# A change to a kernel

A Trainium2 kernel in raw Bass. Each change is traced through the code before it is run; then its result is given, and at the end why.

## The inputs

From the reference program:

~~~python
D_MODEL = 1024
BATCH = 1
SEQ = 256
DEPTH = 1
N_MEM = 256
EPS = 1e-6
GLA_HEADS = 4
GLA_DK = D_MODEL // 16
GLA_DV = D_MODEL // 8
GLA_RANK = 16
GLA_GATE_NORMALIZER = 16.0
GLA_CHUNK = 64
MOBA_HEADS = 4
MOBA_DH = D_MODEL // 16
MOBA_BLOCK = 256
MOBA_TOPK = 3
MOBA_QBLOCK = 128
MEM_HEADS = 4
MEM_DH = D_MODEL // 16
GLA_QK_W = GLA_HEADS * GLA_DK
GLA_V_W = GLA_HEADS * GLA_DV
MOBA_W = MOBA_HEADS * MOBA_DH
MEM_W = MEM_HEADS * MEM_DH
D_MIX = GLA_V_W + MOBA_W + MEM_W
IN_SPLITS = (GLA_QK_W, GLA_QK_W, GLA_V_W, GLA_V_W, GLA_RANK, MOBA_W, MOBA_W, MOBA_W, MEM_W)
D_IN = sum(IN_SPLITS)
N_GROUPS = 4
EXPERTS_PER_GROUP = 8
N_EXPERTS = N_GROUPS * EXPERTS_PER_GROUP
MOE_TOPK = 2
MOE_FF = D_MODEL // 2
MOE_BLOCK = 128
DEPTH_2 = 2
N_MIXERS = 2
N_ATTN_LAYERS = (DEPTH_2 + 1) // 2
N_SSM_LAYERS = DEPTH_2 // 2
HEAD_DIM = 64
N_HEADS = D_MODEL // (2 * HEAD_DIM)
Q_BLOCK = 128
REL_BUCKETS = 32
REL_MAX_DIST = 128
GROUP_CH = 16
GROUPS = D_MODEL // GROUP_CH
SSM_STATE = 64
def setup_inputs(seed=0):
    out = dict(first_inputs(seed))
    for name, value in second_inputs(seed + 1).items():
        if name != "x":
            out[name + "_2"] = value
    return out
def setup_inputs(seed=0):
    import zlib
    import numpy as np
    out = dict(_drawn_inputs(seed))
    spreads = {}
    factors = {'mem_norm_g': 8.0,
     'gla_out_norm_g': 22.44,
     'moba_q_norm_g': 31.181,
     'moba_k_norm_g': 27.407,
     'mem_q_norm_g': 8.0,
     'mem_k_norm_g': 8.0,
     'b_router_group': 51.615,
     'b_router_expert': 24.718,
     'ssm_lam_re_2': 200.0,
     'ssm_c_re_2': 123.528,
     'ssm_c_im_2': 124.536,
     'ssm_b_glu_2': 64.0,
     'b_gla_gk': 3.259,
     'ffn_norm_g': 7.601,
     'attn_subln_g_2': 43.768,
     'ssm_lam_im_2': 33.328,
     'ssm_log_dt_2': 37.248,
     'ssm_b_re_2': 45.736,
     'ssm_b_im_2': 45.584,
     'norm_g_2': 8.0,
     'attn_lam_2': 8.0,
     'rel_bias_2': 5.897,
     'ple_w_gate_2': 3.753}
    for name, (base, spread) in spreads.items():
        noise = np.random.default_rng([zlib.crc32(name.encode()), seed]).standard_normal(out[name].shape)
        drawn = base * np.exp(spread * noise) if base else spread * noise
        out[name] = jnp.asarray(drawn.astype(out[name].dtype))
    for name, factor in factors.items():
        out[name] = (out[name] * factor).astype(out[name].dtype)
    return out
~~~

## The kernel

This version passes the check below. Parts that the changes do not touch are left out, as marked.

~~~python
import math
from collections import namedtuple
from contextlib import ExitStack
import numpy as np
import concourse.bass as bass
from concourse import mybir
F32 = mybir.dt.float32
U32 = mybir.dt.uint32
I32 = mybir.dt.int32
F32R = mybir.dt.float32r
ALU = mybir.AluOpType
ACT = mybir.ActivationFunctionType
AX = mybir.AxisListType
T = 256
# ... lines 15 to 17 left out
SCR = 23500
# ... lines 19 to 47 left out
    def up(self):
        self.n += 1
        return 1
class Order:
    def __init__(self):
        self.place = {}
    def then(self, *names):
        for name in names:
            assert name not in self.place, name
            self.place[name] = len(self.place)
    def __call__(self, *name):
        return self.place[name if len(name) > 1 else name[0]]
class Scr:
    def __init__(self, t, size, at=0):
        self.t, self.size, self.at = t, size, at
    def get(self, *shape):
        n = int(np.prod(shape))
        ap = self.t[:, self.at:self.at + n]
        self.at += n
        assert self.at <= self.size, self.at
        if len(shape) == 2:
            ap = ap.rearrange("p (a b) -> p a b", a=shape[0])
        elif len(shape) == 3:
# ... lines 71 to 83 stand in the diff
).split()
Sems = namedtuple("Sems", SIGNALS)
MUL, ADD, SUB, MAX, MIN = ALU.mult, ALU.add, ALU.subtract, ALU.max, ALU.min
# ... lines 87 to 91 left out
def program(nc, A, out):
    with ExitStack() as ctx:
        def sb(name, shape, dt=F32):
            return ctx.enter_context(nc.sbuf_tensor(name, shape, dt))
# ... lines 96 to 98 left out
        xT = sb("xT", [128, 8, T])
        hT = sb("hT", [128, 8, T])
        sq = sb("sq", [128, 8, T])
        small = sb("small", [128, NSC])
        cst = sb("cst", [128, NCC])
        rstd = sb("rstd", [128, 2, 2 * T])
        flag = sb("flag", [1, 1], I32)
        acc = ctx.enter_context(nc.psum_tensor("acc", [128, 4, 512], F32))
        wkt = [ctx.enter_context(nc.psum_tensor(f"wk{i}", [128, 512], F32)) for i in range(4)]
        acc3 = acc[:, :, :].rearrange("p b (h t) -> p (b h) t", t=T)
        def area(n, *tensors):
            with ExitStack() as c:
                return [c.enter_context(nc.sbuf_tensor(f"{name}{n}", shape, dt)) for name, shape, dt in tensors]
# ... lines 112 to 114 left out
        def cs(name, a=0, b=None):
            x, y = CCOL[name]
            return cst[:, x + a:(y if b is None else x + b)]
        def ng(i, g):
            return sm("norm_g", (i * 8 + g) * 8, (i * 8 + g + 1) * 8)
        def bc(ap, n):
            return ap.rearrange("p (o t) -> p o t", o=1).broadcast_to([128, n, ap.shape[-1]])
        def acc_tile(k):
            return acc[:, k // 2, (k % 2) * T:(k % 2 + 1) * T]
        def pair(b):
            return b[:, :].rearrange("p (a t) -> p a t", a=2)
        def by_k(w, n=8):
            return w.rearrange("p (k n) -> p k n", k=n)
# ... lines 128 to 133 left out
        V, C, G = Own(s.vec), Own(s.scl), Own(s.gps)
        K = Order()
        norms = Order()
# ... lines 137 to 145 stand in the diff
            n = len(units)
            units[name] = (n, src, ncols)
            gone[n] = after if isinstance(after, list) else [after]
        def tile(name):
            n, _, ncols = units[name]
            return ring[:, n % NSLOT, 0:ncols]
# ... lines 152 to 154 left out
        def bank_in(e, k):
            if k >= 4:
                e.wait_ge(freed[k % 4], k // 4)
            return wkt[k % 4]
        def bank_out(e, k):
            e.wait_ge(s.filled, k + 1)
# ... lines 161 to 175 stand in the diff
            e.wait_ge(s.sq, squares(name) + 1)
            b = bank_in(e, k)
            for i, g in enumerate(groups):
                for j in g:
                    m = e.matmul(b[:, i * T:(i + 1) * T], ones, sq[:, j, :], start=j == g[0], stop=j == g[-1])
            m.then_inc(s.filled, 1)
        def root(e, name, n=1):
            k = K("norm", name)
            b = bank_out(e, k)
            e.activation(rstd[:, norms(name) % 2, 0:n * T], b[:, 0:n * T], ACT.Sqrt, bias=cs("eps")).then_inc(freed[k % 4], 1)
        def inverse(e, name, n=1):
            bank_read(e, K("norm", name))
            row = rstd[:, norms(name) % 2, 0:n * T]
            e.reciprocal(row, row).then_inc(s.vec, V.up())
            e.wait_ge(s.vec, V.n)
            return [row[:, i * T:(i + 1) * T] for i in range(n)]
# ... lines 192 to 208 stand in the diff
            b = bank_in(e, k)
            for i in range(8):
                m = e.matmul(b[:, 0:256], lhs[:, i, q * 128:(q + 1) * 128], w[:, i, :], start=i == 0, stop=i == 7)
            m.then_inc(s.filled, 1)
        scr1, = area("_mix", ("scr", [128, SCR], F32))
        S1 = Scr(scr1, SCR)
        mix = S1.get(8, T)
# ... lines 216 to 252 left out
        for x, src, u in (("mbq", "u_in", 6), ("mbk", "u_in", 7)):
# ... lines 254 to 258 left out
        for x, src, u in (("mq", "u_in", 8), ("mk", "u_mem", 0)):
# ... lines 260 to 267 left out
        def attend_pe(e, a):
            for pr in range(2):
                bo = acc[:, pr, 0:T]
                for j in range(2):
# ... lines 272 to 281 left out
                    for kt in range(2):
                        for q in range(2):
                            m = e.transpose(b[:, kt * T + q * 128:kt * T + (q + 1) * 128], Sb[h % 3][:, q, kt * 128:(kt + 1) * 128],
                                            cs("ident"))
# ... lines 286 to 292 stand in the diff
        def attend_dve(e, a, bias):
            for h in range(4):
                S, t = Sb[h % 3], st[h % 3]
                b3 = pair(bank_out(e, K("S", a, h)))
                if bias is None:
                    e.tensor_scalar(S, b3, 0.125, None, MUL).then_inc(freed[K("S", a, h) % 4], 1)
# ... lines 299 to 388 left out
        def mixer_pe(e):
            e.wait_ge(s.ld_cst, 16)
            e.wait_ge(s.ld_small, 16)
            sums(e, "mem", cs("onesD"), [range(8)])
# ... lines 393 to 399 stand in the diff
            m.then_inc(s.filled, 1)
# ... lines 401 to 479 left out
        def mixer_dve(e):
            e.wait_ge(s.ld_cst, 16)
            e.wait_ge(s.ld_small, 16)
            e.memset(qz, 0.0).then_inc(s.vec, V.up())
            e.memset(ATm, 0.0).then_inc(s.vec, V.up())
# ... lines 485 to 491 stand in the diff
                m = e.tensor_scalar(cum[:, j, :], b[:, j * T:(j + 1) * T], sm("b_gk", j, j + 1), 0.0, ADD, MIN)
            m.then_inc(s.gl_in, 1)
            e.wait_ge(s.gl, 1)
            e.tensor_tensor(gl, cum, gl, SUB).then_inc(s.vec, V.up())
# ... lines 496 to 556 left out
            for q in range(2):
                b = bank_out(e, K("mv", q))
                for h in range(4):
                    o = 64 * (h % 2)
# ... lines 561 to 568 stand in the diff
        scr2, WS, Xp, MH, gtail, shift = area(
# ... lines 570 to 572 left out
        L = S2.get(2, 36)
# ... lines 574 to 586 left out
        gm, goh, gex, gsum = R[:, :, 0:1], R[:, :, 1:5], R[:, :, 5:9], R[:, :, 9:10]
# ... lines 588 to 594 stand in the diff
# ... lines 595 to 648 left out
        def down_pe(e, u):
# ... lines 650 to 652 left out
            for t in range(2):
# ... lines 654 to 656 left out
                for hf in range(2):
                    for z in range(2):
                        m = e.matmul(wkt[2 + hf][:, :], MH[:, u % 2, t, :], w[:, z, hf * 512:(hf + 1) * 512],
# ... lines 660 to 668 stand in the diff
                for k in range(8):
                    m = e.matmul(b[:, q * 36:(q + 1) * 36], hT[:, k, q * 128:(q + 1) * 128], wr[:, k, :], start=k == 0, stop=k == 7)
            m.then_inc(s.filled, 1)
# ... lines 672 to 788 left out
        def y_tail(e, x, hf):
# ... lines 790 to 793 left out
            e.activation(ysm[x // 2 % 2][hi, hf * 512:(hf + 1) * 512], wkt[2 + hf][lo, :], ACT.Copy).then_inc(s.m_yl, 1)
        def y_add(e, x, hf):
            hi, _ = side(2 * x)
            y = ysm[x // 2 % 2][hi, hf * 512:(hf + 1) * 512]
# ... lines 798 to 805 stand in the diff
# ... lines 806 to 968 left out
        def late_sp(e):
            e.wait_ge(s.flag, 1)
            v = e.value_load(flag[0:1, 0:1])
            with e.If(v != 0):
# ... lines 973 to 979 stand in the diff
                    e.dma_start(b_tile(n), A["u_moe"][n]).then_inc(b_landed[(n + branch_at) % NSLOT], 16)
                e.wait_ge(s.b_end, 1)
        def late_pe(e):
# ... lines 983 to 991 left out
# ... lines 992 to 998 stand in the diff
# ... lines 999 to 1018 left out
        def late_act(e):
            e.wait_ge(s.flag, 1)
            v = e.value_load(flag[0:1, 0:1])
            with e.If(v != 0):
                for f in range(NU):
# ... lines 1024 to 1027 left out
                    if f % 4 == 0:
# ... lines 1029 to 1032 left out
                        e.activation(cb[x % 2], b[:, 0:T], ACT.Copy).then_inc(b_freed[row_use(x) % 4], 1)
                e.wait_ge(s.b_end, 1)
        def late_dve(e):
# ... lines 1036 to 1042 stand in the diff
                    x = f // 4
                    if f % 4 == 0:
                        if x >= 2:
                            e.wait_ge(s.b_filled, row_use(x - 2) + 1)
                        e.tensor_copy(GT_[x % 2][0:32, 0:128], cs("ident", x, x + 1)[0:32, :].broadcast_to([32, 128])).then_inc(s.b_pick, 1)
# ... lines 1048 to 1057 left out
                e.wait_ge(s.b_dn, NU)
# ... lines 1059 to 1066 stand in the diff
            norms.then(("ffn", c))
# ... lines 1068 to 1071 left out
            K.then(("norm", ("ffn_out", c)))
# ... lines 1073 to 1103 stand in the diff
                e.activation(DN[:, f % 3, 0, :], w[:, 2048:3072], ACT.Copy).then_inc(s.f_dh, 1)
            else:
# ... lines 1106 to 1134 stand in the diff
                e.wait_ge(s.f_g, n + 1)
# ... lines 1136 to 1138 left out
                    e.wait_ge(s.f_dn, c * (NF - 1) + f - 1)
# ... lines 1140 to 1150 stand in the diff
                e.wait_ge(s.f_dl, n + 1)
# ... lines 1152 to 1158 left out
            k_ = K("norm", ("ffn", c))
            bsq = bank_in(e, k_)
            for f in range(NF):
# ... lines 1162 to 1164 left out
                for k in range(8):
                    if f == 0:
                        e.wait_ge(s.f_xs, 8 * c + k + 1)
                        m = e.matmul(bsq[:, 0:T], cs("onesD"), sq[:, k, :], start=k == 0, stop=k == 7)
                        if k == 7:
                            m.then_inc(s.filled, 1)
# ... lines 1171 to 1193 stand in the diff
                if f == 0:
                    row, = inverse(e, ("ffn", c))
# ... lines 1196 to 1202 left out
                e.tensor_tensor(U_, b[:, T:2 * T], row, MUL).then_inc(freed[k % 4], 1)
# ... lines 1204 to 1206 left out
                e.wait_ge(s.f_hh, n + 1)
# ... lines 1208 to 1279 stand in the diff
        o2 = S3.get(8, T)
# ... lines 1281 to 1285 left out
        lm = [S3.get(2), S3.get(2)]
# ... lines 1287 to 1293 stand in the diff
                load(("qk", u), A["u_qkv"][u], 2048, (s.filled, K("qk", u) + 1))
# ... lines 1295 to 1302 left out
            for c in range(4):
                load(("o", c), A["u_o"][c], 2048, (s.o2, c + 1))
# ... lines 1305 to 1313 stand in the diff
            e.wait_ge(s.lamt, 1)
# ... lines 1315 to 1326 left out
            for h in range(8):
# ... lines 1328 to 1350 left out
                e.activation(o2[:, h, :], b[:, 0:T], ACT.Copy).then_inc(freed[k % 4], 1)
            for p in range(4):
                bank_read(e, K("O2", 2 * p + 1))
                square(e, ("o2", p), o2[:, 2 * p:2 * p + 2, :], 2)
# ... lines 1355 to 1371 stand in the diff
                    token_major(e, K("V", c, q), by_k(tile(("V", c))), hT, q)
# ... lines 1373 to 1403 left out
            for c in range(4):
                arrived(e, ("o", c))
                w = by_k(tile(("o", c)))
                for k in range(8):
                    for d in range(2 * c, 2 * c + 2):
# ... lines 1409 to 1418 stand in the diff
            lv = sm("lamv").rearrange("p (a b n) -> p a b n", a=2, b=2)
            e.tensor_tensor(lamt, lv[:, :, 0, :], lv[:, :, 1, :], MUL).then_inc(s.vec, V.up())
            e.wait_ge(s.vec, V.n)
            e.tensor_reduce(lam[:, 0:2], lamt, AX.X, ADD).then_inc(s.lamt, 1)
# ... lines 1423 to 1452 left out
            e.tensor_scalar(g, g, 1.0 - (0.8 - 0.6), None, MUL).then_inc(s.vec, V.up())
            e.wait_ge(s.vec, V.n)
            for p in range(4):
                rows = inverse(e, ("o2", p), 2)
# ... lines 1457 to 1467 stand in the diff
        Cre, Cim, Cx, Cy = (S4.get(32, 32) for _ in range(4))
        th, nn, tmpa = ([S4.get(T) for _ in range(2)] for _ in range(3))
        tab = [S4.get(2, T) for _ in range(3)]
        pr, pq, ww = ([S4.get(2, T) for _ in range(2)] for _ in range(3))
        md = [S4.get(4, T) for _ in range(3)]
        zz = S4.get(8, T)
# ... lines 1474 to 1487 stand in the diff
            e.activation(tmp, f, ACT.Abs).then_inc(s.scl, C.up())
            e.activation(s_out, f, ACT.Sin, scale=TWO_PI * (1 - 1e-7))
            e.wait_ge(s.scl, C.n)
            e.activation(c_out, tmp, ACT.Sin, scale=-TWO_PI, bias=cs("halfpi")).then_inc(done, 1)
        def tables_act(e, i):
            if i >= 3:
                e.wait_ge(s.W, i - 2)
# ... lines 1495 to 1505 stand in the diff
            e.wait_ge(s.fr, 1)
# ... lines 1507 to 1511 left out
            for u in range(4):
# ... lines 1513 to 1515 left out
                    bank_read(e, K("val", u - 1))
# ... lines 1517 to 1525 stand in the diff
            for a, Bt in enumerate((Bre, Bim)):
# ... lines 1527 to 1536 stand in the diff
            e.wait_ge(s.ssB, 1)
            for i in range(NS):
# ... lines 1539 to 1542 left out
                dst = acc[rr, k // 2, (k % 2) * T:(k % 2 + 1) * T]
# ... lines 1544 to 1547 left out
            for u in range(4):
                arrived(e, ("gate", u))
# ... lines 1550 to 1556 stand in the diff
                e.wait_ge(s.vec, V.n)
            def tables(i):
                ph, th_, nn_ = phi[:, i:i + 1], th[i % 2], nn[i % 2]
                own(e.tensor_scalar(nn_, cs("tvec"), ph, MAGIC, MUL, ADD))
                own(e.tensor_scalar(nn_, nn_, MAGIC, None, SUB))
# ... lines 1562 to 1569 stand in the diff
            e.wait_ge(s.rx, 1)
# ... lines 1571 to 1628 left out
            for u in range(4):
# ... lines 1630 to 1632 left out
                for j in range(2):
                    c = 2 * u + j
# ... lines 1635 to 1647 stand in the diff
# ... lines 1648 to 1686 left out
        def _(e):
# ... lines 1688 to 1695 left out
# ... lines 1696 to 1704 stand in the diff
# ... lines 1705 to 1715 left out
        def _(e):
# ... lines 1717 to 1727 left out
    K, N = w.shape
    return np.ascontiguousarray(w.reshape(K // 128, 128, N).transpose(1, 0, 2).reshape(128, -1))
def _glu_units(wg, wu, wd):
    n, _, F = wg.shape
# ... lines 1732 to 1739 left out
    gu = np.stack([w.reshape(n, 8, 128, 2, 256).transpose(0, 3, 2, 1, 4) for w in (wg, wu)], 4)
    gu = gu.reshape(2 * n, 128, 4096)
    dn = wd.reshape(n, 2, 2, 128, 1024).transpose(0, 1, 3, 2, 4).reshape(2 * n, 128, 2048)
# ... lines 1743 to 1804 left out
    a["u_ple"] = np.stack([c([_ktile(f["ple_w_gate_2"][i][:, h:h + 256]),
                              _ktile(f["ple_w_proj_2"][i][:, h:h + 256])], 1)
                           for i in range(2) for h in range(0, 1024, 256)])
# ... lines 1808 to 1837 left out
        src = f[k][0].reshape(8, 4, 2, 64, 16).transpose(0, 1, 2, 4, 3)
# ... lines 1839 to 1843 left out
        src = f[k][0].reshape(32, 2, 16, 64).transpose(0, 1, 3, 2)
# ... lines 1845 to 1849 left out
def kernel(**inputs):
# ... lines 1851 to 1856 left out
    arrays, A = {}, {}
    for name, a in lay.items():
        arrays[f"in_{name}"] = a
        A[name] = nc.dram_tensor(f"in_{name}", a.shape, _mybir.dt.from_np(a.dtype), kind="ExternalInput").ap()
    for name in ("sBre", "sBim"):
        A[name] = A[name].rearrange("p (a b) -> p a b", a=8)
    for name in ("sCre", "sCim"):
        A[name] = A[name].rearrange("p (a b) -> p a b", a=32)
    A["mbias"] = A["mbias"].rearrange("p (a b) -> p a b", a=4)
    A["rscratch"] = nc.dram_tensor("rscratch", (16, 512), F32, kind="Internal").ap()
# ... lines 1867 to 1871 left out
~~~

## The check

Each version is built for the chip and then run in the instruction-level simulator with its race detector on. The run must end, and the outputs must be finite and agree with the reference within bounds. A version can fail by a data race, a semaphore race, a deadlock, NaN or inf, wrong values, a read of memory that it has not written, or a refusal by the build. The simulator fills memory that was never written with NaN and refuses most reads of bytes that still belong to an earlier tile.

## Change 1, to the kernel above

~~~diff
--- before.py
+++ after.py
@@ -71,13 +71,13 @@
             ap = ap.rearrange("p (a b c) -> p a b c", a=shape[0], b=shape[1])
         return ap
 SIGNALS = (
-    "ld_x ld_cst ld_small ld_mem ld_mb ld_p ld_ssm fin x_out vec scl gps fence "
-    "filled acc_full acc_free sq sqk h x_new "
+    "ld_x ld_cst ld_small ld_mem ld_mb ld_p ld_ssm fin vec scl gps left_pe left_act left_dve left_pool "
+    "filled acc_full acc_free sq sqk gk h x_new "
     "E gl_in gl cum expN glc expE mixed vz S P attn "
     "logits gex gexd e2 e2d M flag late h2 sel m_hi m_lo m_used m_gl m_fold m_sil m_act m_tr m_mh m_mhl "
     "m_yl m_y m_gat m_xh m_xl m_gt m_G m_comb m_shift "
     "f_gh f_gl f_dh f_dl f_xh f_xl f_xs f_g f_s f_p f_hh f_hl f_dn f_as "
-    "sig ple "
+    "ple_y "
     "rvec rv lamt lame zq q2 kf V S2 P2 o2 o2n "
     "dtx tB rx fr sn ssB tab th md W drive y_ gelu "
     "b_filled b_cT b_pick b_row b_sil b_hid b_dn b_end"
@@ -137,9 +137,18 @@
         squares = Order()
         fulls = Order()
         fulls.then("gla", ("att", 0, 0), ("att", 0, 1), ("att", 1, 0), ("att", 1, 1), *[("ffn", c) for c in range(4)])
-        accs = Order()
-        accs.then("gla", ("att", 0, 0), ("att", 0, 1), ("att", 1, 0), ("att", 1, 1), "mix", "moe", ("ffn", 0), "o",
-                  ("ffn", 1), ("ple", 0), ("ffn", 2), "ssm", ("ffn", 3), ("ple", 1))
+        x_at = Order()
+        x_at.then("mix", ("ffn", 0), "o", ("ffn", 1), ("ple", 0), ("ffn", 2), "ssm", ("ffn", 3), ("ple", 1))
+        sq_at = Order()
+        sq_at.then("ffn", ("ffn_out", 0), "qkv", "o_out", ("ffn_out", 1), ("ple", 0), ("ple_out", 0), ("ffn_out", 2), "ssm", "z",
+                   ("ffn_out", 3), ("ple", 1), ("ple_out", 1))
+        g_at = Order()
+        g_at.then(("ffn_out", 0), "o_out", ("ffn_out", 1), ("ple_out", 0), ("ffn_out", 2), "z", ("ffn_out", 3), ("ple_out", 1))
+        gave = {"moe": (s.x_new, 4), ("ffn", 0): (s.acc_free, 6)}
+        for n, name in enumerate((("att", 0, 0), ("att", 0, 1), ("att", 1, 0), ("att", 1, 1), "mix")):
+            gave[name] = (s.acc_free, n + 1)
+        for n, name in enumerate(("o", ("ffn", 1), ("ple", 0), ("ffn", 2), "ssm", ("ffn", 3), ("ple", 1))):
+            gave[name] = (s.gk, 4 * n + 4)
         units = {}
         gone = {}
         def load(name, src, ncols, after):
@@ -161,15 +170,22 @@
             return wkt[k % 4]
         def bank_read(e, k):
             e.wait_ge(freed[k % 4], k // 4 + 1)
-        def acc_in(e, *name):
-            if accs(*name):
-                e.wait_ge(s.acc_free, accs(*name))
+        def acc_in(e, name):
+            if name in gave:
+                e.wait_ge(*gave[name])
         def acc_out(e, *name):
             e.wait_ge(s.acc_full, fulls(*name) + 1)
+        def leave(e):
+            e.drain().then_inc({nc.tensor: s.left_pe, nc.scalar: s.left_act, nc.vector: s.left_dve, nc.gpsimd: s.left_pool}[e], 1)
+        def enter(e, n):
+            for x in (s.left_pe, s.left_act, s.left_dve, s.left_pool):
+                e.wait_ge(x, n)
         def fence(e, n):
-            e.drain().then_inc(s.fence, 1)
-            e.wait_ge(s.fence, 4 * n)
+            leave(e)
+            enter(e, n)
         def square(e, name, src, n=8):
+            if squares(name):
+                e.wait_ge(s.filled, K("norm", list(squares.place)[squares(name) - 1]) + 1)
             e.activation(sq[:, 0:n, :], src, ACT.Square).then_inc(s.sq, 1)
         def sums(e, name, ones, groups):
             k = K("norm", name)
@@ -192,17 +208,57 @@
         def scaled(e, name, dst, src, g):
             row, = inverse(e, name)
             for k in range(8):
-                m = e.scalar_tensor_tensor(out=dst[:, k, :], in0=src[:, k, :], scalar=g[:, k:k + 1], in1=row, op0=MUL, op1=MUL)
-            m.then_inc(s.h, 1)
+                e.scalar_tensor_tensor(out=dst[:, k, :], in0=src[:, k, :], scalar=g[:, k:k + 1], in1=row, op0=MUL, op1=MUL).then_inc(s.h, 1)
+        def h_tile(e, name, k=7):
+            e.wait_ge(s.h, 8 * h_at[name] + k + 1)
+        def x_pair(e, name, j):
+            e.wait_ge(s.x_new, 4 * x_at(name) + j + 1)
+        def squares_act(e, name, after):
+            for j in range(4):
+                x_pair(e, after, j)
+                e.activation(sq[:, 2 * j:2 * j + 2, :], xT[:, 2 * j:2 * j + 2, :], ACT.Square).then_inc(s.sqk, 1)
+        def sums_pe(e, name):
+            k = K("norm", name)
+            b = bank_in(e, k)
+            for j in range(4):
+                e.wait_ge(s.sqk, 4 * sq_at(name) + j + 1)
+                for i in range(2 * j, 2 * j + 2):
+                    m = e.matmul(b[:, 0:T], cs("onesD"), sq[:, i, :], start=i == 0, stop=i == 7)
+            m.then_inc(s.filled, 1)
+        def add_act(e, name, src, g, ready):
+            for j in range(4):
+                ready(j)
+                e.activation(sq[:, 2 * j:2 * j + 2, :], src[:, 2 * j:2 * j + 2, :], ACT.Square).then_inc(s.sqk, 1)
+            for k in range(8):
+                m = e.activation(hT[:, k, :], src[:, k, :], ACT.Copy, scale=g[:, k:k + 1])
+                if k % 2:
+                    m.then_inc(s.gk, 1)
+            root(e, name)
+        def add_dve(e, name, share=1.0):
+            row, = inverse(e, name)
+            def plus(j):
+                e.wait_ge(s.vec, done[j])
+                e.tensor_tensor(xT[:, 2 * j:2 * j + 2, :], xT[:, 2 * j:2 * j + 2, :], sq[:, 2 * j:2 * j + 2, :], ADD).then_inc(s.x_new, 1)
+            done = []
+            for j in range(4):
+                e.wait_ge(s.gk, 4 * g_at(name) + j + 1)
+                e.scalar_tensor_tensor(out=sq[:, 2 * j:2 * j + 2, :], in0=hT[:, 2 * j:2 * j + 2, :], scalar=share, in1=bc(row, 2),
+                                       op0=MUL, op1=MUL).then_inc(s.vec, V.up())
+                done.append(V.n)
+                if j:
+                    plus(j - 1)
+            plus(3)
         for name in ("mem", "attn"):
             squares.then(name)
             norms.then(name)
             K.then(("norm", name))
-        h_at = {"mem": 1, "attn": 2, "ffn": 3, "qkv": 4, ("ple", 0): 5, "ssm": 6, ("ple", 1): 7}
-        def feature_major(e, k, w, rhs, n=2):
+        h_at = {"mem": 0, "attn": 1, "ffn": 2, "qkv": 3, ("ple", 0): 4, "ssm": 5, ("ple", 1): 6}
+        def feature_major(e, k, w, rhs, n=2, new=None):
             b = bank_in(e, k)
             for j in range(n):
                 for i in range(8):
+                    if new and j == 0:
+                        h_tile(e, new, i)
                     m = e.matmul(b[:, j * T:(j + 1) * T], w[:, i, j * 128:(j + 1) * 128], rhs[:, i, :], start=i == 0, stop=i == 7)
             m.then_inc(s.filled, 1)
         def token_major(e, k, w, lhs, q):
@@ -286,7 +342,7 @@
                     m.then_inc(s.filled, 1)
                     bank_read(e, k)
                     if j == 0:
-                        acc_in(e, "att", a, pr)
+                        acc_in(e, ("att", a, pr))
                     for kt in range(2):
                         m = e.matmul(bo, vz[:, kt, h, :], pT[h % 2][:, kt, :], start=j == 0 and kt == 0, stop=j == 1 and kt == 1)
                     m.then_inc(s.attn, 1) if j == 0 else m.then_inc(s.acc_full, 1)
@@ -393,7 +449,7 @@
             sums(e, "attn", cs("onesD"), [range(8)])
             arrived(e, "q")
             w0 = by_k(tile("q"))
-            e.wait_ge(s.h, h_at["attn"])
+            h_tile(e, "attn")
             b = bank_in(e, K("lr"))
             for k in range(8):
                 m = e.matmul(b[0:16, 0:T], w0[:, k, 256:272], hT[:, k, :], start=k == 0, stop=k == 7)
@@ -485,7 +541,7 @@
             e.wait_ge(s.ld_mem, 16)
             scaled(e, "mem", mh, hT, sm("mem_g"))
             e.wait_ge(s.ld_x, 16)
-            e.wait_ge(s.h, h_at["mem"])
+            h_tile(e, "mem")
             scaled(e, "attn", hT, xT, sm("attn_g"))
             b = bank_out(e, K("gk"))
             for j in range(2):
@@ -561,8 +617,9 @@
                     m = e.tensor_copy(vz[:, q, h, o:o + 64], b[:, h * 64:h * 64 + 64])
                 m.then_inc(freed[K("mv", q) % 4], 1)
             attend_dve(e, 1, None)
-            e.wait_ge(s.mixed, 4)
-            e.tensor_tensor(xT[:, :, :], xT[:, :, :], acc3, ADD).then_inc(s.acc_free, 1)
+            for c in range(4):
+                e.wait_ge(s.mixed, c + 1)
+                e.tensor_tensor(xT[:, 2 * c:2 * c + 2, :], xT[:, 2 * c:2 * c + 2, :], acc3[:, 2 * c:2 * c + 2, :], ADD).then_inc(s.x_new, 1)
         def mixer_pool(e):
             fence(e, 1)
         S2SIZE = 4900
@@ -588,7 +645,6 @@
         les, m1, oh1, les2 = R[:, :, 10:18], R[:, :, 18:19], R[:, :, 19:27], R[:, :, 27:35]
         m2, oh2, e2, p1, p2 = R[:, :, 35:36], R[:, :, 36:44], R[:, :, 44:45], R[:, :, 45:46], R[:, :, 46:47]
         c8, both, mtop = R[:, :, 48:56], R[:, :, 64:72], R[:, :, 95:96]
-        squares.then("ffn")
         norms.then("ffn")
         K.then(("norm", "ffn"), "logits", "rank", *[("h2", q, hf) for q in range(2) for hf in range(2)])
         before_moe = [sum(1 for k in K.place.values() if k % 4 == i) for i in range(4)]
@@ -660,9 +716,9 @@
                                      start=u % 2 == 0 and t == 0 and z == 0, stop=u % 2 == 1 and t == 1 and z == 1, skip_group_check=True)
                 m.then_inc(s.m_used, 1)
         def moe_pe(e):
-            fence(e, 2)
-            sums(e, "ffn", cs("onesD"), [range(8)])
-            e.wait_ge(s.h, h_at["ffn"])
+            leave(e)
+            sums_pe(e, "ffn")
+            h_tile(e, "ffn")
             wr = by_k(sm("w_r"))
             b = bank_in(e, K("logits"))
             for q in range(2):
@@ -798,8 +854,9 @@
             e.wait_ge(s.m_yl, 2 * x + hf + 1)
             e.tensor_tensor(y, wkt[2 + hf][hi, :], y, ADD).then_inc(s.m_y, 1)
         def moe_act(e):
-            fence(e, 2)
-            square(e, "ffn", xT[:, :, :])
+            leave(e)
+            squares_act(e, "ffn", "mix")
+            enter(e, 2)
             split_hi(e, *parts[0:4])
             root(e, "ffn")
             e.activation(shift[64:128, :], cs("ident", 64, 128)[64:128, :], ACT.Copy).then_inc(s.m_shift, 1)
@@ -973,7 +1030,7 @@
                 for n in range(branch_at - NSLOT, branch_at):
                     for w in gone[n]:
                         e.wait_ge(*w)
-                e.wait_ge(s.acc_free, accs("moe") + 1)
+                e.wait_ge(*gave["ffn", 0])
                 for n in range(2 * NH + 1):
                     if n >= NSLOT:
                         e.wait_ge(s.b_filled, use_of(2 * ((n - NSLOT) // 2) + 1) + 1)
@@ -992,7 +1049,7 @@
             e.wait_ge(s.flag, 1)
             v = e.value_load(flag[0:1, 0:1])
             with e.If(v != 0):
-                e.wait_ge(s.acc_free, accs("moe") + 1)
+                e.wait_ge(*gave["ffn", 0])
                 b = b_in(e, 0)
                 for q in range(2):
                     m = e.transpose(b[0:32, q * 128:(q + 1) * 128], late[:, q, :], cs("ident"))
@@ -1036,7 +1093,7 @@
             e.wait_ge(s.flag, 1)
             v = e.value_load(flag[0:1, 0:1])
             with e.If(v != 0):
-                e.wait_ge(s.acc_free, accs("moe") + 1)
+                e.wait_ge(*gave["ffn", 0])
                 b = b_out(e, 0)
                 e.tensor_copy(combT[0:32, :], b[0:32, 0:T]).then_inc(b_freed[0], 1)
                 for f in range(NU):
@@ -1059,8 +1116,12 @@
                 e.tensor_tensor(xT[:, :, :], xT[:, :, :], acc3, ADD).then_inc(s.b_end, 1)
                 e.wait_ge(s.b_end, 1)
         NF = FF_TILES
-        ffn_area = [area(f"_ffn{c}", ("gu", [128, 2, 2, 2048], F32R), ("dn", [128, 3, 2, 1024], F32R),
-                         ("hx", [128, 2, 8, T], F32R), ("hh", [128, 2, 2, T], F32R)) for c in range(4)]
+        GU0 = sb("gu0", [128, 2, 2048], F32R)
+        HX = sb("hx", [128, 2, 8, T], F32R)
+        ffn_area = [area(f"_ffn{c}", ("gu", [128, 2, 2048], F32R), ("dn", [128, 3, 2, 1024], F32R), ("hh", [128, 2, 2, T], F32R))
+                    for c in range(4)]
+        def gu_of(c, f):
+            return ffn_area[c][0] if f % 2 else GU0
         rest_order = [("ffn", 0), "attn", ("ffn", 1), ("ple", 0), ("ffn", 2), "ssm", ("ffn", 3), ("ple", 1)]
         fence_of = {x: 3 + n for n, x in enumerate(rest_order)}
         def plan_ffn(c):
@@ -1073,31 +1134,10 @@
         def ffn_g(c):
             a = ((c // 2) * 8 + 4 * (c % 2)) * 8
             return sm("norm_g", a, a + 8), sm("norm_g", a + 8, a + 16)
-        x_at = {("ffn", 0): 8, "o": 16, ("ffn", 1): 24, ("ffn", 2): 32, ("ffn", 3): 40}
-        def norm_add_act(e, name):
-            for k in range(8):
-                e.activation(sq[:, k, :], acc3[:, k, :], ACT.Square).then_inc(s.sqk, 1)
-            root(e, name)
-        def norm_add_pe(e, name, base):
-            k_ = K("norm", name)
-            b = bank_in(e, k_)
-            for k in range(8):
-                e.wait_ge(s.sqk, base + k + 1)
-                m = e.matmul(b[:, 0:T], cs("onesD"), sq[:, k, :], start=k == 0, stop=k == 7)
-            m.then_inc(s.filled, 1)
-        def norm_add_dve(e, name, g, use, half=False):
-            if half:
-                e.tensor_scalar(g, g, 0.5, None, MUL).then_inc(s.vec, V.up())
-                e.wait_ge(s.vec, V.n)
-            row, = inverse(e, name)
-            for k in range(8):
-                e.scalar_tensor_tensor(out=sq[:, k, :], in0=acc3[:, k, :], scalar=g[:, k:k + 1], in1=row, op0=MUL, op1=MUL
-                                       ).then_inc(s.vec if k < 7 else s.acc_free, V.up() if k < 7 else 1)
-                e.wait_ge(*((s.vec, V.n) if k < 7 else (s.acc_free, accs(*use) + 1)))
-                e.tensor_tensor(xT[:, k, :], xT[:, k, :], sq[:, k, :], ADD).then_inc(s.x_new, 1)
+        before_ffn = {1: "o", 2: ("ple", 0), 3: "ssm"}
         def ffn_split_hi(e, c, f, dn):
             w = tile(("ffn", c, f))
-            GU, DN, _, _ = ffn_area[c]
+            _, DN, _ = ffn_area[c]
             if dn:
                 if f >= 3:
                     e.wait_ge(s.f_dn, c * (NF - 1) + f - 2)
@@ -1106,29 +1146,38 @@
                 arrived(e, ("ffn", c, f))
                 if f >= 2:
                     e.wait_ge(s.filled, K("u", c, f - 2) + 1)
-                e.activation(GU[:, f % 2, 0, :], w[:, 0:2048], ACT.Copy).then_inc(s.f_gh, 1)
+                e.activation(gu_of(c, f)[:, 0, :], w[:, 0:2048], ACT.Copy).then_inc(s.f_gh, 1)
         def ffn_split_lo(e, c, f, dn):
             w = tile(("ffn", c, f))
-            GU, DN, _, _ = ffn_area[c]
+            _, DN, _ = ffn_area[c]
             if dn:
                 e.wait_ge(s.f_dh, c * NF + f + 1)
                 e.tensor_tensor(DN[:, f % 3, 1, :], w[:, 2048:3072], DN[:, f % 3, 0, :].bitcast(F32), SUB).then_inc(s.f_dl, 1)
             else:
                 e.wait_ge(s.f_gh, c * NF + f + 1)
-                e.tensor_tensor(GU[:, f % 2, 1, :], w[:, 0:2048], GU[:, f % 2, 0, :].bitcast(F32), SUB).then_inc(s.f_gl, 1)
+                e.tensor_tensor(gu_of(c, f)[:, 1, :], w[:, 0:2048], gu_of(c, f)[:, 0, :].bitcast(F32), SUB).then_inc(s.f_gl, 1)
+        def ffn_early_act(e, c):
+            ffn_split_hi(e, c, 0, False)
+        def ffn_early_dve(e, c):
+            ffn_split_lo(e, c, 0, False)
         def ffn_act(e, c):
-            fence(e, fence_of["ffn", c])
-            _, _, HX, HH = ffn_area[c]
-            g, _ = ffn_g(c)
-            ffn_split_hi(e, c, 0, False)
-            ffn_split_hi(e, c, 0, True)
+            leave(e)
+            if c == 0:
+                enter(e, fence_of["ffn", 0])
+                ffn_early_act(e, 0)
+            _, _, HH = ffn_area[c]
+            g, g_out = ffn_g(c)
             for k in range(8):
+                if c and k % 2 == 0:
+                    x_pair(e, before_ffn[c], k // 2)
                 e.activation(HX[:, 0, k, :], xT[:, k, :], ACT.Copy, scale=g[:, k:k + 1]).then_inc(s.f_xh, 1)
                 e.activation(sq[:, k, :], xT[:, k, :], ACT.Square).then_inc(s.f_xs, 1)
+            enter(e, fence_of["ffn", c])
             for f in range(NF):
                 n = c * NF + f
                 if f == 0:
                     root(e, ("ffn", c))
+                    ffn_split_hi(e, c, 0, True)
                 if f + 1 < NF:
                     ffn_split_hi(e, c, f + 1, False)
                 G_, U_, S_ = (hT[:, 3 * (f % 2) + i, :] for i in range(3))
@@ -1140,11 +1189,10 @@
                 e.activation(HH[:, f % 2, 0, :], U_, ACT.Copy).then_inc(s.f_hh, 1)
                 if f + 1 < NF:
                     ffn_split_hi(e, c, f + 1, True)
-            acc_out(e, ("ffn", c))
-            norm_add_act(e, ("ffn_out", c))
+            add_act(e, ("ffn_out", c), acc3, g_out, lambda j: acc_out(e, "ffn", c))
         def ffn_pe(e, c):
-            fence(e, fence_of["ffn", c])
-            GU, DN, HX, HH = ffn_area[c]
+            leave(e)
+            _, DN, HH = ffn_area[c]
             def down(f):
                 n = c * NF + f
                 e.wait_ge(s.f_hl, n + 1)
@@ -1171,23 +1219,26 @@
                         e.wait_ge(s.f_xl, 8 * c + k + 1)
                     for a in range(2):
                         for i, (x, y) in enumerate(THREE):
-                            m = e.matmul(b[:, a * T:(a + 1) * T], GU[:, f % 2, x, a * 1024 + k * 128:a * 1024 + (k + 1) * 128],
+                            m = e.matmul(b[:, a * T:(a + 1) * T], gu_of(c, f)[:, x, a * 1024 + k * 128:a * 1024 + (k + 1) * 128],
                                          HX[:, y, k, :], start=k == 0 and a == 0 and i == 0, stop=k == 7 and i == 2, skip_group_check=True)
                 m.then_inc(s.filled, 1)
                 if f:
                     down(f - 1)
             down(NF - 1)
-            norm_add_pe(e, ("ffn_out", c), x_at["ffn", c] - 8)
+            sums_pe(e, ("ffn_out", c))
         def ffn_dve(e, c):
-            fence(e, fence_of["ffn", c])
-            _, _, HX, HH = ffn_area[c]
-            g, g_out = ffn_g(c)
-            ffn_split_lo(e, c, 0, False)
-            ffn_split_lo(e, c, 0, True)
+            leave(e)
+            if c == 0:
+                enter(e, fence_of["ffn", 0])
+                ffn_early_dve(e, 0)
+            _, DN, HH = ffn_area[c]
+            g, _ = ffn_g(c)
             for k in range(8):
                 e.wait_ge(s.f_xh, 8 * c + k + 1)
                 e.scalar_tensor_tensor(out=HX[:, 1, k, :], in0=xT[:, k, :], scalar=g[:, k:k + 1], in1=HX[:, 0, k, :].bitcast(F32),
                                        op0=MUL, op1=SUB).then_inc(s.f_xl, 1)
+            enter(e, fence_of["ffn", c])
+            ffn_split_lo(e, c, 0, True)
             for f in range(NF):
                 n = c * NF + f
                 k = K("u", c, f)
@@ -1208,72 +1259,66 @@
                 e.tensor_tensor(HH[:, f % 2, 1, :], U_, HH[:, f % 2, 0, :].bitcast(F32), SUB).then_inc(s.f_hl, 1)
                 if f + 1 < NF:
                     ffn_split_lo(e, c, f + 1, True)
-            norm_add_dve(e, ("ffn_out", c), g_out, (("ffn", c),), half=True)
+            add_dve(e, ("ffn_out", c), 0.5)
         def ffn_pool(e, c):
-            fence(e, fence_of["ffn", c])
+            leave(e)
         def ple_area(i):
-            scr, = area(f"_ple{i}", ("scr", [128, SCR], F32))
-            S = Scr(scr, SCR, 1536)
+            scr, = area(f"_ple{i}", ("scr", [128, 2560], F32))
+            S = Scr(scr, 2560)
             return S.get(2, T), S.get(8, T)
         ple_tiles = [ple_area(i) for i in range(2)]
         def plan_ple(i):
-            squares.then(("ple", i))
             norms.then(("ple", i))
             K.then(("norm", ("ple", i)), *[("g", i, c) for c in range(4)])
             for c in range(4):
-                load(("ple", i, c), A["u_ple"][4 * i + c], 2560, (s.ple, 4 * i + c + 1))
-            squares.then(("ple_out", i))
+                load(("ple", i, c), A["u_ple"][4 * i + c], 2560, (s.filled, K("g", i, c) + 1))
             norms.then(("ple_out", i))
             K.then(("norm", ("ple_out", i)))
         def ple_act(e, i):
-            fence(e, fence_of["ple", i])
+            leave(e)
+            squares_act(e, ("ple", i), ("ffn", 2 * i + 1))
+            root(e, ("ple", i))
             pTt, sg = ple_tiles[i]
+            enter(e, fence_of["ple", i])
             e.dma_start(pTt, A["pT"][i].rearrange("(k p) t -> p k t", p=128)).then_inc(s.ld_p, 16)
-            square(e, ("ple", i), xT[:, :, :])
-            root(e, ("ple", i))
             for c in range(4):
                 k = K("g", i, c)
                 b = bank_out(e, k)
                 e.activation(sg[:, 2 * c:2 * c + 2, :], pair(b), ACT.Sigmoid).then_inc(freed[k % 4], 1)
-            e.wait_ge(s.acc_free, accs("ple", i) + 1)
-            square(e, ("ple_out", i), sg)
-            root(e, ("ple_out", i))
+            if i == 0:
+                ffn_early_act(e, 2)
+            add_act(e, ("ple_out", i), sg, ng(i, 7), lambda j: e.wait_ge(s.ple_y, 4 * i + j + 1))
         def ple_pe(e, i):
-            fence(e, fence_of["ple", i])
+            leave(e)
             pTt, sg = ple_tiles[i]
-            sums(e, ("ple", i), cs("onesD"), [range(8)])
-            e.wait_ge(s.h, h_at["ple", i])
+            sums_pe(e, ("ple", i))
             e.wait_ge(s.ld_p, 16 * (i + 1))
-            acc_in(e, "ple", i)
+            acc_in(e, ("ple", i))
             for c in range(4):
                 arrived(e, ("ple", i, c))
                 w = tile(("ple", i, c))
-                feature_major(e, K("g", i, c), by_k(w[:, 0:2048]), hT)
                 wp = by_k(w[:, 2048:2560], 2)
                 for k in range(2):
                     for d in range(2 * c, 2 * c + 2):
-                        m = e.matmul(acc_tile(d), wp[:, k, (d % 2) * 128:(d % 2 + 1) * 128], pTt[:, k, :], start=k == 0 and d % 2 == 0,
-                                     stop=k == 1, skip_group_check=True)
-                m.then_inc(s.ple, 1)
-            sums(e, ("ple_out", i), cs("onesD"), [range(8)])
+                        e.matmul(acc_tile(d), wp[:, k, (d % 2) * 128:(d % 2 + 1) * 128], pTt[:, k, :], start=k == 0 and d % 2 == 0,
+                                 stop=k == 1, skip_group_check=True)
+                feature_major(e, K("g", i, c), by_k(w[:, 0:2048]), hT, new=("ple", i) if c == 0 else None)
+            sums_pe(e, ("ple_out", i))
         def ple_dve(e, i):
-            fence(e, fence_of["ple", i])
+            leave(e)
             pTt, sg = ple_tiles[i]
             scaled(e, ("ple", i), hT, xT, ng(i, 6))
-            e.wait_ge(s.ple, 4 * i + 4)
-            bank_read(e, K("g", i, 3))
-            e.tensor_tensor(sg, sg, acc3, MUL).then_inc(s.acc_free, 1)
-            row, = inverse(e, ("ple_out", i))
-            g = ng(i, 7)
-            for k in range(8):
-                m = e.scalar_tensor_tensor(out=hT[:, k, :], in0=sg[:, k, :], scalar=g[:, k:k + 1], in1=row, op0=MUL, op1=MUL)
-            m.then_inc(s.vec, V.up())
-            e.wait_ge(s.vec, V.n)
-            e.tensor_tensor(xT[:, :, :], xT[:, :, :], hT[:, :, :], ADD).then_inc(s.x_out, 1)
+            for c in range(4):
+                y = sg[:, 2 * c:2 * c + 2, :]
+                bank_read(e, K("g", i, c))
+                e.tensor_tensor(y, y, acc3[:, 2 * c:2 * c + 2, :], MUL).then_inc(s.ple_y, 1)
+                if c == 2 and i == 0:
+                    ffn_early_dve(e, 2)
+            add_dve(e, ("ple_out", i))
         def ple_pool(e, i):
-            fence(e, fence_of["ple", i])
-        scr3, = area("_att", ("scr", [128, SCR], F32))
-        S3 = Scr(scr3, SCR, 1536)
+            leave(e)
+        scr3, = area("_att", ("scr", [128, 16000], F32))
+        S3 = Scr(scr3, 16000)
         qz2 = S3.get(16, T)
         kf = S3.get(8, T)
         Vt = S3.get(2, 1024)
@@ -1287,7 +1332,6 @@
         rvec = S3.get(512)
         lamt = S3.get(2, 64)
         def plan_attn():
-            squares.then("qkv")
             norms.then("qkv")
             K.then(("norm", "qkv"), "rel", *[("qk", u) for u in range(8)], *[("V", c, q) for c in range(4) for q in range(2)])
             for u in range(8):
@@ -1305,9 +1349,10 @@
             norms.then("o_out")
             K.then(("norm", "o_out"))
         def attn_act(e):
-            fence(e, fence_of["attn"])
-            square(e, "qkv", xT[:, :, :])
+            leave(e)
+            squares_act(e, "qkv", ("ffn", 0))
             root(e, "qkv")
+            enter(e, fence_of["attn"])
             bank_read(e, K("rel"))
             rdram = A["rscratch"]
             e.dma_start(rdram, rvec[0:16, :]).then_inc(s.rv, 16)
@@ -1355,17 +1400,16 @@
                 if p >= 2:
                     e.wait_ge(s.o2n, p - 1)
                 root(e, ("o2", p), 2)
-            e.wait_ge(s.o2, 4)
-            norm_add_act(e, "o_out")
+            ffn_early_act(e, 1)
+            add_act(e, "o_out", acc3, ng(0, 3), lambda j: e.wait_ge(s.o2, j + 1))
         def attn_pe(e):
-            fence(e, fence_of["attn"])
-            sums(e, "qkv", cs("onesD"), [range(8)])
+            leave(e)
+            sums_pe(e, "qkv")
             b = bank_in(e, K("rel"))
             e.matmul(b[0:16, :], sm("relb")[0:32, :], cs("bucket")[0:32, :], start=True, stop=True).then_inc(s.filled, 1)
-            e.wait_ge(s.h, h_at["qkv"])
             for u in range(8):
                 arrived(e, ("qk", u))
-                feature_major(e, K("qk", u), by_k(tile(("qk", u))), hT)
+                feature_major(e, K("qk", u), by_k(tile(("qk", u))), hT, new="qkv" if u == 0 else None)
             for c in range(4):
                 arrived(e, ("V", c))
                 for q in range(2):
@@ -1409,10 +1453,11 @@
                         m = e.matmul(acc_tile(d), w[:, k, (d % 2) * 128:(d % 2 + 1) * 128], o2[:, k, :], start=k == 0 and d % 2 == 0,
                                      stop=k == 7, skip_group_check=True)
                 m.then_inc(s.o2, 1)
-            norm_add_pe(e, "o_out", x_at["o"] - 8)
+            sums_pe(e, "o_out")
         def attn_dve(e):
-            fence(e, fence_of["attn"])
+            leave(e)
             scaled(e, "qkv", hT, xT, ng(0, 2))
+            enter(e, fence_of["attn"])
             k = K("rel")
             b = bank_out(e, k)
             e.tensor_tensor(rvec[0:16, :], b[0:16, :], cs("cut")[0:16, :], ADD).then_inc(freed[k % 4], 1)
@@ -1457,11 +1502,12 @@
                 for j in range(2):
                     m = e.scalar_tensor_tensor(out=o2[:, 2 * p + j, :], in0=o2[:, 2 * p + j, :], scalar=g, in1=rows[j], op0=MUL, op1=MUL)
                 m.then_inc(s.o2n, 1)
-            norm_add_dve(e, "o_out", ng(0, 3), ("o",))
+            ffn_early_dve(e, 1)
+            add_dve(e, "o_out")
         def attn_pool(e):
-            fence(e, fence_of["attn"])
-        scr4, = area("_ssm", ("scr", [128, SCR], F32))
-        S4 = Scr(scr4, SCR, 1536)
+            leave(e)
+        scr4, = area("_ssm", ("scr", [128, 18400], F32))
+        S4 = Scr(scr4, 18400)
         r_, phi, wre, wim = (S4.get(32) for _ in range(4))
         tA, tB, tC, tE = (S4.get(32) for _ in range(4))
         Bre, Bim = S4.get(8, 128), S4.get(8, 128)
@@ -1474,14 +1520,12 @@
         zs = S4.get(2, T)
         NS = 32
         def plan_ssm():
-            squares.then("ssm")
             norms.then("ssm")
             K.then(("norm", "ssm"), *[("drive", i) for i in range(NS)])
             for u in range(4):
                 K.then(("gate", u), ("val", u))
                 load(("gate", u), A["u_glu"][2 * u], 2048, (s.filled, K("gate", u) + 1))
                 load(("val", u), A["u_glu"][2 * u + 1], 2048, (s.filled, K("val", u) + 1))
-            squares.then("z")
             norms.then("z")
             K.then(("norm", "z"))
         def sincos_act(e, s_out, c_out, f, tmp, done):
@@ -1495,11 +1539,12 @@
             e.wait_ge(s.th, i + 1)
             sincos_act(e, tab[i % 3][:, 1, :], tab[i % 3][:, 0, :], th[i % 2], tmpa[i % 2], s.tab)
         def ssm_act(e):
-            fence(e, fence_of["ssm"])
+            leave(e)
+            squares_act(e, "ssm", ("ffn", 2))
+            root(e, "ssm")
+            enter(e, fence_of["ssm"])
             for x, n in ((Bre, "sBre"), (Bim, "sBim"), (Cx, "sCre"), (Cy, "sCim")):
                 e.dma_start(x, A[n]).then_inc(s.ld_ssm, 16)
-            square(e, "ssm", xT[:, :, :])
-            root(e, "ssm")
             e.activation(tA, sm("log_dt"), ACT.Exp).then_inc(s.dtx, 1)
             e.wait_ge(s.tB, 1)
             e.activation(r_, tB, ACT.Exp).then_inc(s.rx, 1)
@@ -1517,9 +1562,8 @@
                 for j in range(2):
                     m = e.activation(zs[:, j, :], b[:, j * T:(j + 1) * T], ACT.Sigmoid, bias=sm("b_glu", 8 + 2 * u + j, 9 + 2 * u + j))
                 m.then_inc(freed[k % 4], 1)
-            bank_read(e, K("val", 3))
-            square(e, "z", zz)
-            root(e, "z")
+            ffn_early_act(e, 3)
+            add_act(e, "z", zz, ng(1, 3), lambda j: bank_read(e, K("val", j)))
         def drive_pe(e, i):
             k, rr = i // 4, slice(32 * (i % 4), 32 * (i % 4) + 32)
             b = bank_in(e, K("drive", i))
@@ -1527,10 +1571,10 @@
                 m = e.matmul(b[:, a * T:(a + 1) * T], Bt[rr, k, :], hT[rr, k, :], start=True, stop=True)
             m.then_inc(s.filled, 1)
         def ssm_pe(e):
-            fence(e, fence_of["ssm"])
-            sums(e, "ssm", cs("onesD"), [range(8)])
+            leave(e)
+            sums_pe(e, "ssm")
             e.wait_ge(s.ld_ssm, 64)
-            e.wait_ge(s.h, h_at["ssm"])
+            h_tile(e, "ssm")
             drive_pe(e, 0)
             drive_pe(e, 1)
             acc_in(e, "ssm")
@@ -1550,7 +1594,7 @@
                 feature_major(e, K("gate", u), by_k(tile(("gate", u))), hT)
                 arrived(e, ("val", u))
                 feature_major(e, K("val", u), by_k(tile(("val", u))), hT)
-            sums(e, "z", cs("onesD"), [range(8)])
+            sums_pe(e, "z")
         def ssm_dve(e):
             def own(m):
                 m.then_inc(s.vec, V.up())
@@ -1562,8 +1606,9 @@
                 if i >= 2:
                     e.wait_ge(s.tab, i - 1)
                 e.scalar_tensor_tensor(out=th_, in0=cs("tvec"), scalar=ph, in1=nn_, op0=MUL, op1=SUB).then_inc(s.th, 1)
-            fence(e, fence_of["ssm"])
+            leave(e)
             scaled(e, "ssm", hT, xT, ng(1, 2))
+            enter(e, fence_of["ssm"])
             e.wait_ge(s.dtx, 1)
             own(e.tensor_tensor(tB, sm("lam_re"), tA, MUL))
             e.tensor_tensor(tC, sm("lam_im"), tA, MUL).then_inc(s.tB, 1)
@@ -1635,13 +1680,8 @@
                     m = e.scalar_tensor_tensor(out=zz[:, c, :], in0=b[:, j * T:(j + 1) * T], scalar=sm("b_glu", c, c + 1), in1=zs[:, j, :],
                                                op0=ADD, op1=MUL)
                 m.then_inc(freed[k % 4], 1)
-            row, = inverse(e, "z")
-            g = ng(1, 3)
-            for k in range(8):
-                m = e.scalar_tensor_tensor(out=hT[:, k, :], in0=zz[:, k, :], scalar=g[:, k:k + 1], in1=row, op0=MUL, op1=MUL)
-            m.then_inc(s.vec, V.up())
-            e.wait_ge(s.vec, V.n)
-            e.tensor_tensor(xT[:, :, :], xT[:, :, :], hT[:, :, :], ADD).then_inc(s.acc_free, 1)
+            ffn_early_dve(e, 3)
+            add_dve(e, "z")
         def ssm_pool(e):
             fence(e, fence_of["ssm"])
             for i in range(NS):
@@ -1696,9 +1736,10 @@
             ssm_act(e)
             ffn_act(e, 3)
             ple_act(e, 1)
-            e.wait_ge(s.x_out, 2)
-            e.dma_start(out.rearrange("(k p) t -> p k t", p=128), xT[:, :, :]).then_inc(s.fin, 16)
-            e.wait_ge(s.fin, 16)
+            for j in range(4):
+                x_pair(e, ("ple", 1), j)
+                e.dma_start(out.rearrange("(k p) t -> p k t", p=128)[:, 2 * j:2 * j + 2, :], xT[:, 2 * j:2 * j + 2, :]).then_inc(s.fin, 16)
+            e.wait_ge(s.fin, 64)
         @block.vector
         def _(e):
             mixer_dve(e)
~~~

### Trace

1. Hunks in order.
- SIGNALS: `fence`, `x_out`, `sig`, `ple` go; `left_pe/act/dve/pool`, `gk`, `ple_y` come.
- `accs` gives way to `x_at`, `sq_at`, `g_at` and `gave`.
- `fence` is split into `leave`/`enter`; `square` gains a wait.
- `scaled` increments `h` per tile; new `squares_act`, `sums_pe`, `add_act`, `add_dve` touch sq, hT, xT, rstd.
- Mixer: xT is added per pair.
- MoE: squares come before the fence; PE only leaves.
- Late path waits on `gave["ffn", 0]`.
- FFN: GU0 and HX become permanent; odd tiles stay in the area; early splits.
- PLE: smaller area, per-pair product, acc matmuls before the gate.
- Attention and SSM: areas of 16000 and 18400 floats, squares before `enter`, early splits.
- Output: four DMAs on `fin`.

2. Phase counting. Each engine leaves once per phase, so `enter(e, n)` wants n on four counters, each raised by one engine. The leave is a drain at the phase start and waits for no other engine, so no cycle forms. Pool runs ahead through ffn0, attn, ffn1, ple0 and ffn2 (only `leave(e)`), then meets `fence(e, fence_of["ssm"])`. It touches no area in between. Closed.

3. x_new. Mixer gives 1..4 with `.then_inc(s.x_new, 1)`; `x_at("mix")` is 0. ffn0 gives 5..8, o 9..12, and ple 1, at index 8, gives 33..36. The last output wait is 4·8+3+1 = 36. All come from VectorE in that order; the late addition raises `b_end` instead. Closed.

4. sqk and gk. ScalarE's order is ffn, ffn_out0, qkv, o_out, ffn_out1, ple0, ple_out0, ffn_out2, ssm, z, ffn_out3, ple1, ple_out1, which is `sq_at`, four each. `g_at` has eight names; each `add_act` raises gk at k = 1, 3, 5, 7. "o" wants gk 4 (ffn_out0), ("ple", 0) wants 12 (ffn_out1), ssm wants 20 (ffn_out2), ("ple", 1) wants 28 (ffn_out3). Each is the previous holder of acc. For ffn2 the 16 means ple_out0, which follows VectorE's last acc read through `ple_y`. These agree.

5. acc_free. The mixer addition no longer raises it, so the old constant 7 after moe becomes 6: gla, four att, moe. `gave["moe"]` is x_new 4, after all four mixer reads. The raising lines of gla, att and moe are left out; 6 matches the old `accs("moe") + 1` less one.

6. PSUM banks. Does per-pair reading collide with PE? `acc3` pair j is bank j, and `acc_tile(d)` is bank d // 2. In "o", unit c fills d = 2c, 2c+1, then raises o2; ScalarE squares bank j after o2 ≥ j+1 while PE writes bank j+1. In PLE, unit c's acc matmuls precede `feature_major`, whose last matmul raises `filled`; the Trainium skill states that MATMULs complete in program order. The sigmoid then raises freed and `bank_read(e, K("g", i, c))` lets VectorE read bank c. The mixer's `mixed` increments are left out; the four-count of the old wait fits one per bank.

7. add_act/add_dve on sq. ScalarE fills sq pairs 0..3; PE sums them; root raises freed; `inverse` waits for that. So VectorE's overwrite of sq at j = 0 follows PE's reads. It waits gk 4·g_at+1 before reading hT 0, 1. `plus(0)` runs after j = 1 with `e.wait_ge(s.vec, done[0])`; `plus(3)` is last. The next phase squares sq pair j only after x_new j, raised by the very addition that read it. Ordered, first to last pair.

8. hT as destination of `add_act`. FFN: U_ and S_ live in hT tiles 0..5. Their last reader is the low split raising `f_hl`, on which `down(NF - 1)` and so acc_full wait. Attention: q, k and v matmuls precede o2. PLE: all four `ready(j)` come before the first copy, and `ple_y` 4 implies gate 3 completed. SSM: `bank_read(e, K("val", 3))` follows the gate and val matmuls. The next `scaled` write to hT is by VectorE after its own reads and a waited `inverse`. Closed.

9. rstd has two slots. root for index n+2 follows x_new of n+1, hence VectorE's use of n. For the four o2 rows, `o2n` guards p ≥ 2; o_out waits o2, whose matmuls need all normalised pairs. Closed.

10. GU0 and HX against areas. Areas are released on return, so GU0 and HX, created after the mixer and moe areas, can overlay those but not the later areas allocated while they live. First writes, c = 0: `enter(e, fence_of["ffn", 0])` stands before `ffn_early_act(e, 0)` and before HX. For c = 1, attention's enter wants left_pe 4, after ffn0's matmuls; VectorE entered too. For c = 2, ScalarE passed ple0's enter and VectorE follows through f_gh. For c = 3, both entered ssm. HX at c ≥ 1 is rewritten after x_pair, which follows acc_full of the previous FFN. Closed.

11. Deadlock by the moved dn split? At f = 0 VectorE issues all eight f_xl, then enters, then waits f_dh. ScalarE issues f_xh/f_xs, enters, roots, then does dn. PE needs f_gl of tile 0 (done early) and f_xs, f_xl; its k = 7 sum raises filled for root. No cycle. The early splits of c = 1, 2 and 3 wait on a ring tile whose slot is freed by `filled` (c = 1, 3) or `f_dl` (c = 2); in attention PE's o matmuls need o2n, which VectorE issues before `ffn_early_dve(e, 1)`. In PLE, VectorE's early split after c = 2 waits on ScalarE after sigmoid 3, which needs only PE and the freed banks. f_gh stays in order: tile 0 first.

12. PE without enter. It writes only PSUM. The late branch shares wkt banks: could ffn0's sums hit a bank still being read? The matmul waits f_xs, raised by ScalarE after enter 3, which covers all four engines. moe_pe's logits wait h = 24. `fence(e, 2)` of moe_dve is not shown changed. SBUF reads follow producers that entered.

13. h counts: mem 8, attn 16, ffn 24, qkv 32. `h_tile(e, new, i)` at qkv first trip wants 25, last 32. Other uses of h, and acc_in calls in the FFN's left-out lines, cannot be checked.

14. Sizes. SSM: 256 + 2048 + 4096 + 1536 + 1536 + 3072 + 3072 + 2048 + 512 = 18176 ≤ 18400. PLE: 512 + 2048 = 2560 exactly. FFN with GU0 and HX totals 19456 floats as before. SSM now ends 26592 floats past the base, against 23500; ring and moe area are left out, so no total forms.

15. New operands. ScalarE Copy with a per-partition scale from PSUM to hT is a legal read; share 0.5 is an immediate replacing the halving of g. `bc(row, 2)` matches [128, 2, 256]. In `square`, o2 p waits on filled of the previous sums, which its root already awaited; p = 0 waits on a mixer norm. Output: 4 × 16 = 64, waited only in full.

16. Forecast. No fault stands. The riskiest access is the early write of GU0 during attention, closed by `enter(e, fence_of["attn"])` on both engines. Remaining doubt lies in left-out callers of renamed helpers and the SBUF total. A pass is expected.

Verdict before the run: it passes the check (chance of passing: 80 in 100).

### Result

The version passed the check. It also gave the right result on a Trainium2 chip.

## Why change 1 passed

A near version failed with a data race:

~~~text
RaceCondition: Single-core race (core 0)
WRITE(rstd) without proper synchronization with prior op WRITE(rstd) which is DVE instruction #1431, but this WRITE is only synchronized with DVE instructions through #1430.
Prior Instruction I-25952 : DVE Reciprocal wait:S[freed0]>=48 out=[dt.float32@rstd_set+512:[[1024, 128], [1, 256]]] in=[dt.float32@rstd_set+512:[[1024, 128], [1, 256]]]  update:S[vec]++1
Current Instruction I-21742 : ACT Activation wait:S[filled]>=189 out=[dt.float32@rstd_set+512:[[1024, 128], [1, 256]]] in=[dt.float32@wk0_set:[[512, 128], [1, 256]], dt.float32@cst_set+776:[[2571, 128], [1, 1]], 1, 0] func=ActivationFunctionType.Sqrt  update:S[freed0]++1
~~~

From that version to this one:

~~~diff
--- before.py
+++ after.py
@@ -1546,5 +1546,4 @@
             for x, n in ((Bre, "sBre"), (Bim, "sBim"), (Cx, "sCre"), (Cy, "sCim")):
                 e.dma_start(x, A[n]).then_inc(s.ld_ssm, 16)
-            root(e, "ssm")
             e.activation(tA, sm("log_dt"), ACT.Exp).then_inc(s.dtx, 1)
             e.wait_ge(s.tB, 1)
~~~

`rstd` has only two slots, and each must see this order: one Sqrt by ScalarE, one reciprocal by VectorE, then VectorE's reads of the row (for "ssm", those in `scaled`). For "ssm" the change puts `root(e, "ssm")` before `enter(e, fence_of["ssm"])`, straight after `squares_act(e, "ssm", ("ffn", 2))`, and removes the old call after the DMA starts. That leaves one Sqrt, whose `freed` increment releases VectorE's `inverse`.

The near version kept the second call after the DMA starts. Its `bank_out` waits only for `filled`, already reached by the first call. So ScalarE writes `rstd+512` again, and the simulator names DVE Reciprocal I-25952 and ACT Activation I-21742 as two unordered writes.

The enter in between does not help. `ssm_dve` runs `leave(e)` before `scaled`, so `left_dve` is raised before the reciprocal. The message agrees: ScalarE is synchronized only through #1430, while the reciprocal is #1431.

The deciding rule comes from code and message: a `filled` wait orders ScalarE after the matmuls, not after VectorE's use of the row. The repeated call would also raise `freed` for that bank once too often; the effect of that is not run.

The trace in hindsight. The forecast was right. Step 9 decided it for `rstd`, but only partly: it ordered different norms in a slot and never checked that each norm has exactly one `root`.

Step 9 is false where it says "root for index n+2 follows x_new of n+1". Norm index 10 is ("ffn_out", 0), and index 9, ("ffn", 0), raises no `x_new`; there the order comes through `f_hl`, the down matmuls and `acc_full`.

Step 12 is false where it says "SBUF reads follow producers that entered". `squares_act`, the "qkv" and "ssm" calls of `scaled`, and the `HX` writes for c ≥ 1 run before their phase's `enter`, and `ple_dve` never enters. The calls before an `enter` can, because `sq`, `hT` and `HX` do not belong to any phase's area, and the counters `sqk`, `h`, `f_xs` and `f_xl` order PE's reads; `ple_dve` also writes `sg`, which is in its phase's area, but only behind `bank_read(e, K("g", i, c))`, whose sigmoid ScalarE issues after its own `enter`.

The recounts 36, 28, 24, 18176, 2560 and 19456 hold. Steps 5, 6, 12, 13 and 14 left doubts on unprinted lines; the pass settles the space total and shows no checker failure from the left-out callers.

To carry over. When a producer call is moved ahead of a fence, check that the old call is gone, and that any fence relied on is signalled after the consumer's use rather than before it.
